# A change to a kernel

A Trainium2 kernel in raw Bass. Each change is traced through the code before it is run; then its result is given, and at the end why.

## The inputs

From the reference program:

~~~python
D_MODEL = 1024
BATCH = 1
SEQ = 128
DEPTH = 1
DEC_BATCH = 1
DEC_SEQ = 512
PAST_LEN = 256
GRID_W = 64
ATT_WIDTH = D_MODEL // 2
CONV_WIDTH = D_MODEL - ATT_WIDTH
HEAD_DIM = 64
N_ATT_HEADS = ATT_WIDTH // HEAD_DIM
CONV_K = 3
WIN_ROWS_MAX = 8
WIN_COLS = 16
COL_BLOCK = 16
KEY_SPAN = COL_BLOCK + WIN_COLS
N_COL_BLOCKS = GRID_W // COL_BLOCK
CTX_Q_BLOCK = 128
N_GROUPS = 4
EXPERTS_PER_GROUP = 4
N_EXPERTS = N_GROUPS * EXPERTS_PER_GROUP
TOP_K = 2
D_EXPERT = D_MODEL // 4
ALPHA = (2 * DEPTH) ** 0.25
BETA = (8 * DEPTH) ** -0.25
LN_EPS = 1e-5
NEG_INF = -1e30
kernel_name = "hybrid_natten_shortconv_hmoe_diffusion_step"
_drawn_inputs = setup_inputs
def setup_inputs(seed: int = 0) -> dict:
    key = jax.random.key(seed)
    ks = jax.random.split(key, 22)
    D = D_MODEL
    mix = ATT_WIDTH + CONV_WIDTH
    def nrm(k, shape, s):
        return s * jax.random.normal(k, shape, jnp.float32)
    return {
        "x_prompt": nrm(ks[0], (BATCH, SEQ, D), 1.0),
        "x_sample": nrm(ks[1], (DEC_BATCH, DEC_SEQ, D), 1.0),
        "cache_k": nrm(ks[2], (DEC_BATCH, DEPTH, N_ATT_HEADS, PAST_LEN, HEAD_DIM), 1.0),
        "cache_v": nrm(ks[3], (DEC_BATCH, DEPTH, N_ATT_HEADS, PAST_LEN, HEAD_DIM), 1.0),
        "c": nrm(ks[4], (DEC_BATCH, D), 1.0),
        "c_ctx": nrm(ks[5], (D,), 1.0),
        "w_ada": nrm(ks[6], (DEPTH, D, 6 * D), 0.5 * D ** -0.5),
        "b_ada": nrm(ks[7], (DEPTH, 6 * D), 0.02),
        "w_in": nrm(ks[8], (DEPTH, D, 3 * ATT_WIDTH + 3 * CONV_WIDTH), D ** -0.5),
        "conv_w": nrm(ks[9], (DEPTH, CONV_K, CONV_WIDTH), CONV_K ** -0.5),
        "rpb": nrm(ks[10], (DEPTH, N_ATT_HEADS, 2 * WIN_ROWS_MAX - 1, 2 * WIN_COLS - 1), 0.1),
        "w_out": nrm(ks[11], (DEPTH, mix, D), BETA * mix ** -0.5),
        "ln1_g": 1.0 + nrm(ks[12], (DEPTH, D), 0.02),
        "ln1_b": nrm(ks[13], (DEPTH, D), 0.02),
        "w_router_group": nrm(ks[14], (DEPTH, D, N_GROUPS), D ** -0.5),
        "b_router_group": nrm(ks[15], (DEPTH, N_GROUPS), 0.01),
        "w_router_expert": nrm(ks[16], (DEPTH, D, N_EXPERTS), D ** -0.5),
        "b_router_expert": nrm(ks[17], (DEPTH, N_EXPERTS), 0.01),
        "w_expert_in": nrm(ks[18], (DEPTH, N_EXPERTS, D, 2 * D_EXPERT), D ** -0.5),
        "w_expert_out": nrm(ks[19], (DEPTH, N_EXPERTS, D_EXPERT, D), BETA * D_EXPERT ** -0.5),
        "ln2_g": 1.0 + nrm(ks[20], (DEPTH, D), 0.02),
        "ln2_b": nrm(ks[21], (DEPTH, D), 0.02),
    }
def setup_inputs(seed=0):
    import zlib
    import numpy as np
    out = dict(_drawn_inputs(seed))
    spreads = {}
    factors = {'cache_k': 8.0,
     'cache_v': 6.845,
     'rpb': 64.0,
     'ln1_g': 2.789,
     'b_router_group': 159.06,
     'b_router_expert': 45.259,
     'ln2_g': 25.804,
     'ln2_b': 23.994,
     'ln1_b': 3.844}
    for name, (base, spread) in spreads.items():
        noise = np.random.default_rng([zlib.crc32(name.encode()), seed]).standard_normal(out[name].shape)
        drawn = base * np.exp(spread * noise) if base else spread * noise
        out[name] = __import__('jax').numpy.asarray(drawn.astype(out[name].dtype))
    for name, factor in factors.items():
        out[name] = (out[name] * factor).astype(out[name].dtype)
    return out
~~~

## The kernel

This version passes the check below. Parts that the changes do not touch are left out, as marked.

~~~python
import concourse.bass as bass
from concourse import mybir
from contextlib import ExitStack
def build(nc, ins, outs):
    fp32 = mybir.dt.float32
    fp32r = mybir.dt.float32r
    i32 = mybir.dt.int32
    ALU = mybir.AluOpType
    ACT = mybir.ActivationFunctionType
    AX = mybir.AxisListType
    NS = ins["x_sample"].shape[1]
    NP = ins["x_prompt"].shape[1]
    D = ins["x_sample"].shape[2]
    TOK = NS + NP
    P = 128
    KD = D // P
    NT = TOK // P
    TS = NS // P
    HEADS, PAST, DH = ins["cache_k"].shape[2:]
# ... lines 20 to 26 left out
    LOC = ROWS * SPAN
    NE = ins["w_expert_in"].shape[1]
    NG = 4
    EG = NE // NG
    DE = ins["w_expert_out"].shape[2]
    CH = 512
    HALF = TOK // 2
    ALPHA = 2.0 ** 0.25
    EPS = 1e-5
    CAP = P
    MORE = (2 * TOK) // CAP
# ... lines 38 to 45 left out
    UNI = 11600
    C_ID, C_TRI, C_MASK = 0, P, 2 * P
# ... lines 48 to 58 left out
    with ctx:
        def sb(name, shape, dt=fp32):
            return ctx.enter_context(nc.sbuf_tensor(name, shape, dt))
        def sem(name):
            return ctx.enter_context(nc.semaphore(name))
# ... lines 64 to 69 left out
        uni = sb("uni", [P, UNI])
# ... lines 71 to 82 left out
        PS = ctx.enter_context(nc.psum_tensor("PS", [P, 8, 512], fp32))
        ones = rows
        ident = const[:, C_ID:C_ID + P]
# ... lines 86 to 89 left out
        def dram(name, shape, dt=fp32):
            return nc.dram_tensor(name, shape, dt, kind="Internal").ap()
        def dap(t, offset, pattern):
            return bass.AP(tensor=t.tensor, offset=offset, ap=pattern)
# ... lines 94 to 102 left out
        x1 = x_nat
# ... lines 104 to 113 left out
        silu_t = uni[:, 9100:9100 + P]
        mod_row = uni[:, 9300:9300 + 2 * CH].rearrange("p (b n) -> p b n", b=2)
        cond = uni[:, 10340:10340 + 32 * KD].rearrange("p (k j) -> p k j", k=KD)
        stage = uni[:, 5200:5200 + 2 * AW].rearrange("p (b n) -> p b n", b=2)
        vblk = raw[:, 0, :].rearrange("p (j n) -> p j n", j=8)
        ctx_v = uni[:, 0:2 * AW].rearrange("p (j n) -> p j n", j=2)
        ck_T = uni[:, 2 * AW:2 * AW + HP * PAST].rearrange("p (m t) -> p m t", m=HP)
        bias_s = uni[:, 6224:6224 + 2 * 3 * LOC].rearrange("p (b a n) -> p b a n", b=2, a=3)
        prob = uni[:, 7760:7760 + 4 * 512].rearrange("p (b n) -> p b n", b=4)
        prob_T = [[uni[:, 9808:9808 + 512], uni[:, 10320:10320 + 512]], [uni[:, 2048:2048 + 512], uni[:, 10832:10832 + 512]]]
        NO_BIAS = 11344
        no_bias = uni[:, NO_BIAS:NO_BIAS + PAST]
        gate_a = raw[:, 1, 0:2 * D].rearrange("p (j d) -> p j d", j=2)
        lin_a = raw[:, 1, 2 * D:4 * D].rearrange("p (j d) -> p j d", j=2)
        lin_b = [uni[:, 0:D], uni[:, 2 * D:3 * D]]
        ln1_g = uni[:, 3 * D:4 * D]
        ln1_b = uni[:, 4 * D:5 * D]
        h2_rows = uni[:, 5200:5200 + 2 * D].rearrange("p (b d) -> p b d", b=2)
        ln_t = uni[:, 8 * D:10 * D].rearrange("p (b d) -> p b d", b=2)
        h2_T = uni[:, 10 * D:11 * D].rearrange("p (k t) -> p k t", k=KD)
        rt = uni[:, 9700:11264]
        slot_hot = uni[:, 8192:8192 + 2 * NT * P].rearrange("p (i s) -> p i s", i=2 * NT)
        chunk_ge = uni[:, 7248:7248 + 2 * NT * (NE + MORE + 1)].rearrange("p (i c) -> p i c", i=2 * NT)
        chunk_tok = uni[:, 7520:7520 + 2 * NT * (NE + MORE)].rearrange("p (i c) -> p i c", i=2 * NT)
        raw_o = uni[:, 0:2 * 2 * D].rearrange("p (b n) -> p b n", b=2)
        hg = uni[:, 4096:4096 + 2 * D].rearrange("p (b n) -> p b n", b=2)
        y_sb = uni[:, 6144:6144 + 2 * D].rearrange("p (b n) -> p b n", b=2)
        sil = uni[:, 8192:8192 + 3 * DE].rearrange("p (b n) -> p b n", b=3)
        list_s = uni[:, 9480:9480 + NE + MORE].bitcast(i32)
        slot_f = uni[:, 9510:9510 + 2 * NT].rearrange("p (c t) -> p c t", c=2)
        hgT_hi = act_hi[:, 0:2 * D].rearrange("p (b k t) -> p b k t", b=2, k=KD)
        hgT_lo = act_lo[:, 0:2 * D].rearrange("p (b k t) -> p b k t", b=2, k=KD)
        aT_hi = act_hi[:, 2 * D:2 * D + 4 * P].rearrange("p (b k t) -> p b k t", b=2, k=2)
        aT_lo = act_lo[:, 2 * D:2 * D + 4 * P].rearrange("p (b k t) -> p b k t", b=2, k=2)
        wo_hi = act_hi[:, 2560:2560 + 2 * D].rearrange("p (k n) -> p k n", k=2)
# ... lines 149 to 154 stand in the diff
        stat = small[:, 32:56].rearrange("p (b n) -> p b n", b=2)
        mv = small[:, 56:60].rearrange("p (b n) -> p b n", b=2)
        rstd = small[:, 60:62]
        std = small[:, 62:64]
        nbias = small[:, 64:66]
        eps = small[:, 66:67]
        w_ada, w_in, w_out = ins["w_ada"][0], ins["w_in"][0], ins["w_out"][0]
        we_in, we_out = ins["w_expert_in"][0], ins["w_expert_out"][0]
# ... lines 163 to 235 left out
        s_var = sem("variance_ready")
        s_std = sem("std_ready")
        s_nb = sem("norm_scale_ready")
# ... lines 239 to 241 left out
        s_x1 = sem("x1_ready")
# ... lines 243 to 272 left out
        s_over = sem("overflow_table_ready")
        s_ovw = sem("overflow_weights_loaded")
        s_ovc = sem("overflow_column_ready")
        s_ovg = sem("overflow_rows_gathered")
        s_ovs = sem("overflow_rows_stored")
        s_fv = sem("final_vectors_loaded")
        s_fy = [sem(f"final_rows_gathered_{n}") for n in range(NT)]
# ... lines 280 to 287 stand in the diff
        def raw_full(eng, c, h):
            eng.wait_ge(s_raw[SLOT[c]][h], 16 * NTH[c])
        def chunk_src(kind, i):
            w, col = (w_ada, ADA_COL[i]) if kind == "a" else (w_in, IN_ORDER[i]) if i < 6 else (w_out, i - 6)
            return w[:, col * CH:(col + 1) * CH].rearrange("(k p) n -> p k n", p=P)
        def raw_slot(b):
            return raw[:, b, :].rearrange("p (k n) -> p k n", k=KD)
        def w_slot(t, i):
            return t[:, i % 2, :].rearrange("p (k n) -> p k n", k=KD)
# ... lines 297 to 303 left out
        def w_used(eng, i):
            eng.wait_ge(s_acc, SUM0[i + 1])
        def overflow_chunks(eng):
            eng.wait_ge(s_over, 1)
            return eng.value_load(over_i[0:1, 0:1], min_val=0, max_val=MORE)
        def ada_bank(a):
            return 2 + a if a < 2 else 7 if a < 4 else 4 + a % 2
# ... lines 311 to 316 stand in the diff
            sp.dma_start(rows[96:104, :], ins["c"][0].rearrange("(k c) -> k c", c=P)).then_inc(s_small, 16)
            sp.dma_start(rows[104:112, :], ins["c_ctx"].rearrange("(k c) -> k c", c=P)).then_inc(s_small, 16)
            sp.dma_start(rows[0:48, :], ins["b_ada"][0].rearrange("(s c) -> s c", c=P)).then_inc(s_small, 16)
            sp.dma_start(rows[64:76, :], ins["conv_w"][0].rearrange("k (m c) -> (k m) c", c=P)).then_inc(s_small, 16)
            sp.dma_start(const[:, :], ins["const"]).then_inc(s_const, 16)
            def load_chunk(c):
                b, old = SLOT[c], LAST[c]
# ... lines 324 to 327 left out
            def mod_vector(dst, v, j):
                sp.dma_start(dst.rearrange("p (s c) -> p s c", s=KD),
                             dap(mod_dram, (v * KD * 2 + j) * P, [[0, P], [2 * P, KD], [1, P]])).then_inc(s_vec[j], 16)
            for c in STREAM[0:2]:
                load_chunk(c)
            sp.dma_start(x_nat[:, 0:TS, :], ins["x_sample"][0].rearrange("(t p) d -> p t d", p=P)).then_inc(s_x, 16)
            sp.dma_start(x_nat[:, TS, :], ins["x_prompt"][0]).then_inc(s_x, 16)
# ... lines 335 to 339 left out
            for n in range(NB):
                for j in range(2):
                    src = dap(v_dram, (j * 4 * GRID + KEY0[n]) * AW, [[GRID * AW, 4], [AW, SPAN], [1, AW]])
# ... lines 343 to 348 left out
            sp.dma_start(ln1_g, dap(ins["ln1_g"], 0, [[0, P], [1, D]])).then_inc(s_vec[1], 16)
            sp.dma_start(ln1_b, dap(ins["ln1_b"], 0, [[0, P], [1, D]])).then_inc(s_vec[1], 16)
# ... lines 351 to 355 left out
            sp.dma_start(x1[:, NT - 1, :], ins["x_prompt"][0]).then_inc(s_xr[1], 16)
            mod_vector(lin_b[1], 1, 1)
            mod_vector(lin_b[0], 1, 0)
            sp.dma_start(x1[:, 0:TS, :], ins["x_sample"][0].rearrange("(t p) d -> p t d", p=P)).then_inc(s_xr[0], 16)
            def expert_in(e, h):
                slot = e % 2
                if h == 0 or e < 2:
                    sp.wait_ge(s_wlo, e + E0 - 1)
                else:
                    sp.wait_ge(s_wlp, e - 1)
                if e == 1 and h == 0:
                    sp.wait_ge(s_h2, NT)
                src = we_in[e].rearrange("(k p) n -> p k n", p=P)
                sp.dma_start(raw_slot(slot)[:, 4 * h:4 * h + 4, :], src[:, 4 * h:4 * h + 4, :]).then_inc(s_raw[slot][h], 16)
            def expert_out(e):
                slot = e % 2
                if e == 0:
                    sp.wait_ge(s_h2, NT)
                    sp.wait_ge(s_x1, NT)
                elif e >= 2:
# ... lines 376 to 384 stand in the diff
                if e < NE:
                    expert_in(e, 0)
                if e >= 4:
                    expert_out(e - 2)
                if e < NE:
                    expert_in(e, 1)
            sp.wait_ge(s_wlo, E0 + NE - 1)
            sp.wait_ge(s_wlp, NE - 1)
            for j in range(2):
                sp.dma_start(fin_v[:, j, :].rearrange("p (s c) -> p s c", s=KD),
# ... lines 395 to 405 stand in the diff
            nc.gpsimd.memset(rows[:, :], 0.0).then_inc(s_rpz, 1)
            nc.gpsimd.memset(rp_pad, 0.0).then_inc(s_rpz, 1)
            nc.gpsimd.memset(eps, EPS).then_inc(s_rpz, 1)
            pool.wait_ge(s_rpz, 3)
            pool.wait_ge(s_rows, 1)
            nc.gpsimd.memset(ones[:, :], 1.0).then_inc(s_rpz, 1)
            raw_full(pool, ("a", 3), 1)
            pool.dma_start(rp_pad[0:HEADS * DR, RP0:RP0 + 2 * CB - 1],
                           ins["rpb"][0].rearrange("h r c -> (h r) c")).then_inc(s_rp, 16)
# ... lines 415 to 417 left out
            for h in range(HEADS):
                for a in range(3):
                    src = dap(rp_dram, h * DR * RPW + RP0 - CB + 8 * a, [[1, CB], [RPW, DR], [1, SPAN]])
                    pool.dma_start(bias_t[CB * h:CB * h + CB, a, :, :], src).then_inc(s_bt, 16)
            pool.dma_start(ck_nat.rearrange("p a (h d) -> p a h d", h=HEADS)[:, 0],
                           ins["cache_k"][0, 0][:, 0:P, :].rearrange("h t d -> t h d")).then_inc(s_ck, 16)
            pool.dma_start(ck_nat.rearrange("p a (h d) -> p a h d", h=HEADS)[:, 1],
                           ins["cache_k"][0, 0][:, P:2 * P, :].rearrange("h t d -> t h d")).then_inc(s_ck, 16)
            pool.dma_start(wr[:, :, 0:NG], ins["w_router_group"][0].rearrange("(k p) n -> p k n", p=P)).then_inc(s_wrl, 16)
            pool.dma_start(wr[:, :, NG:NG + NE], ins["w_router_expert"][0].rearrange("(k p) n -> p k n", p=P)).then_inc(s_wrl, 16)
            pool.dma_start(rb[:, 0:NG], dap(ins["b_router_group"], 0, [[0, P], [1, NG]])).then_inc(s_rb, 16)
            pool.dma_start(rb[:, NG:NG + NE], dap(ins["b_router_expert"], 0, [[0, P], [1, NE]])).then_inc(s_rb, 16)
# ... lines 430 to 432 left out
            def load_bias(g, a, last_use):
                if g >= 1:
                    pool.wait_ge(s_nm, 2 * (NB * (g - 1) + last_use) + 2)
                for side in range(2):
                    src = dap(bias_dram, (2 * g + side) * CB * 3 * TW + a * TW,
# ... lines 438 to 440 left out
            for j in range(2):
                pool.dma_start(ctx_v[:, j, :].rearrange("p (h d) -> p h d", h=HEADS),
                               ins["cache_v"][0, 0][:, j * P:(j + 1) * P, :].rearrange("h t d -> t h d")).then_inc(s_cv, 16)
# ... lines 444 to 452 left out
            for n, t in enumerate(T_ORDER):
                pool.wait_ge(s_xn, n + 1)
                nc.gpsimd.tensor_tensor(x1[:, t, :], x1[:, t, :], ln1_g, ALU.mult).then_inc(s_plc, 1)
# ... lines 456 to 458 left out
                nc.gpsimd.tensor_tensor(x1[:, t, :], x1[:, t, :], ln1_b, ALU.add).then_inc(s_x1, 1)
            pool.wait_ge(s_lc, 1)
            pool.wait_ge(s_x1, NT)
# ... lines 462 to 487 left out
                    pool.wait_ge(s_ovs, 16 * i + 16)
            for b in range(2):
                pool.wait_ge(s_yst[b], 16 * (NE // 2))
            pool.wait_ge(s_olo, NE)
            pool.wait_ge(s_slot, 1)
            def token_rows(n):
                t = T_ORDER[n]
# ... lines 495 to 520 stand in the diff
            nc.scalar.activation(silu_t[96:112, :], rows[96:112, :], ACT.Exp, scale=-1.0).then_inc(s_silu, 1)
            def split_hi(i, halves=(0, 1)):
                if halves[0] == 0 and i >= 2:
                    w_used(act, i - 2)
                for h in halves:
                    raw_full(act, ("w", i), h)
                    half = slice(h * 4 * CH, (h + 1) * 4 * CH)
                    nc.scalar.activation(w_hi[:, i % 2, half], raw[:, SLOT["w", i], half], ACT.Copy).then_inc(s_whi, 1)
            def mod_copy(a):
# ... lines 530 to 532 left out
                nc.scalar.activation(mod_row[:, a % 2, :], PS[:, ada_bank(a), :], ACT.Copy).then_inc(s_ar, 1)
            def modulate(k):
# ... lines 535 to 539 left out
                nc.scalar.activation(h_tmp[:, k % 2, 0:NS], PS[:, 4 + k % 2, :], ACT.Identity, bias=modc[:, k, 0:1],
                                     scale=modc[:, 8 + k, 0:1]).then_inc(s_h, 1)
                nc.scalar.activation(h_tmp[:, k % 2, NS:TOK], PS[:, 6, 0:NP], ACT.Identity,
                                     bias=modc[:, k, 1:2], scale=modc[:, 8 + k, 1:2]).then_inc(s_hp, 1)
# ... lines 544 to 557 left out
            def evac(i):
# ... lines 559 to 562 left out
                if w == 0:
                    nc.scalar.activation(conv_y[:, m, 1:1 + HALF], PS[:, b, 0:HALF], ACT.Copy)
                    nc.scalar.activation(conv_y[:, m, 1 + HALF:1 + NS], PS[:, b + 1, 0:NS - HALF], ACT.Copy)
                    nc.scalar.activation(conv_y[:, m, 2 + NS:2 + TOK], PS[:, b + 1, NS - HALF:HALF], ACT.Copy).then_inc(s_acc_a, 1)
                elif w == 4:
# ... lines 568 to 572 left out
                    nc.scalar.activation(qT[:, m, NS:TOK], PS[:, b + 1, NS - HALF:HALF], ACT.Copy,
                                         scale=DH ** -0.5).then_inc(s_acc_a, 1)
                elif w == 5:
                    nc.scalar.activation(kT[:, m, 0:HALF], PS[:, b, 0:HALF], ACT.Copy)
                    nc.scalar.activation(kT[:, m, HALF:TOK], PS[:, b + 1, 0:HALF], ACT.Copy).then_inc(s_acc_a, 1)
                else:
# ... lines 579 to 583 left out
                    nc.scalar.activation(stage[:, t % 2, :], PS[:, b, :], ACT.Copy).then_inc(s_acc_a, 1)
# ... lines 585 to 590 left out
            for w in range(6):
# ... lines 592 to 599 left out
                if w == 4:
                    act.wait_ge(s_mrow, 1)
                    nc.scalar.activation(cols[0:64, :], PS[0:64, 7, 0:P], ACT.Copy).then_inc(s_mrs, 1)
                    act.wait_ge(s_mrs, 1)
                    act.dma_start(mod_dram, cols[0:64, :]).then_inc(s_mrd, 16)
            def prompt_k():
                act.wait_ge(s_kp, 1)
                act.wait_ge(s_vout[1], 32)
                nc.scalar.activation(stage[:, 1, :], PS[:, 6, :], ACT.Copy).then_inc(s_kps, 1)
# ... lines 609 to 611 left out
            def conv_hi(m):
# ... lines 613 to 616 left out
                nc.scalar.activation(h_hi[:, 4 + m, NS:TOK], conv_o[:, m, 2 + NS:2 + TOK], ACT.Copy).then_inc(s_chi, 1)
            def exps(v, side):
# ... lines 619 to 622 left out
                if v < PAIRS:
                    nc.scalar.activation(prob[:, b, :], PS[:, bank, :], ACT.Exp, scale=-1.0,
                                         bias=nmax[:, v % 2, 4 * side:4 * side + 1],
                                         accum_out=rsum[:, v % 2, 4 * side:4 * side + 1]).then_inc(s_p, 1)
                else:
                    for j in range(4):
                        i = 4 * side + j
                        a = nc.scalar.activation(prob[:, b, j * P:(j + 1) * P], PS[:, bank, j * P:(j + 1) * P], ACT.Exp,
                                                 bias=nmax[:, v % 2, i:i + 1], accum_out=rsum[:, v % 2, i:i + 1])
                    a.then_inc(s_p, 1)
            def copy_pt(v):
# ... lines 634 to 636 left out
                if v % 2 == 0:
                    nc.scalar.activation(uni[:, 9808:9808 + 1024], PS[:, 4:6, :].rearrange("p a n -> p (a n)"), ACT.Copy).then_inc(s_pts, 1)
                else:
                    nc.scalar.activation(prob_T[1][0], PS[:, 4, :], ACT.Copy)
                    nc.scalar.activation(prob_T[1][1], PS[:, 5, :], ACT.Copy).then_inc(s_pts, 1)
            def mix_hi(g):
# ... lines 643 to 650 left out
                else:
                    nc.scalar.activation(h_hi[:, 0:HP, NS:TOK], src.rearrange("p (m t) -> p m t", m=HP), ACT.Copy).then_inc(s_mhi, 1)
# ... lines 653 to 667 left out
            def h2_copy(n):
# ... lines 669 to 674 left out
                nc.scalar.activation(h2_T[:, 4:8, :], PS[:, 5, :].rearrange("p (k t) -> p k t", k=4), ACT.Copy).then_inc(s_h2c, 1)
            def root(n):
                act.wait_ge(s_var, n + 1)
                nc.scalar.activation(std[:, n % 2:n % 2 + 1], mv[:, n % 2, 1:2], ACT.Sqrt, bias=eps).then_inc(s_std, 1)
            def normed(n):
                act.wait_ge(s_nb, n + 1)
                nc.scalar.activation(x1[:, T_ORDER[n], :], ln_t[:, n % 2, :], ACT.Identity, bias=nbias[:, n % 2:n % 2 + 1],
                                     scale=rstd[:, n % 2:n % 2 + 1]).then_inc(s_xn, 1)
# ... lines 683 to 688 left out
            def expert_whi(e, h):
# ... lines 690 to 696 left out
                nc.scalar.activation(w_hi[:, b, half], raw[:, b, half], ACT.Copy).then_inc((s_whi, s_whp)[h], 1)
            def expert_ohi(e):
# ... lines 699 to 702 left out
                nc.scalar.activation(wo_hi, raw_o[:, b, :].rearrange("p (k n) -> p k n", k=2), ACT.Copy).then_inc(s_ohi, 1)
            def gathered_hi(c, b):
# ... lines 705 to 707 left out
                nc.scalar.activation(hgT_hi[:, b, :, :], PS[:, 2:4, :].rearrange("p a (k t) -> p (a k) t", k=4),
                                     ACT.Copy).then_inc(s_ghi, 1)
            def half_tanh(c, b):
                act.wait_ge(s_hid, c + 1)
                nc.scalar.activation(sil[:, 0, :], PS[:, b, 0:DE], ACT.Tanh, scale=0.5).then_inc(s_ex, 1)
            def act_hi_copy(c, b):
                act.wait_ge(s_at, c + 1)
                nc.scalar.activation(aT_hi[:, b, :, :], PS[:, 4, 0:2 * P].rearrange("p (k t) -> p k t", k=2), ACT.Copy).then_inc(s_ahi, 1)
            def y_copy(c):
# ... lines 717 to 720 left out
                nc.scalar.activation(y_sb[:, b, :], PS[:, 6:8, :].rearrange("p a n -> p (a n)"), ACT.Copy).then_inc(s_ya, 1)
# ... lines 722 to 746 left out
            with act.If(more > 0):
                act.wait_ge(s_yst[1], 16 * (NE // 2))
                with act.Fori(0, more) as i:
# ... lines 750 to 758 left out
                    nc.scalar.activation(w_hi[:, 1, 0:4 * CH], raw[:, 1, 0:4 * CH], ACT.Copy).then_inc(s_whi, 1)
                    nc.scalar.activation(w_hi[:, 1, 4 * CH:8 * CH], raw[:, 1, 4 * CH:8 * CH], ACT.Copy).then_inc(s_whp, 1)
                    act.wait_ge(s_y, i + NE)
                    nc.scalar.activation(wo_hi, raw_o[:, 1, :].rearrange("p (k n) -> p k n", k=2), ACT.Copy).then_inc(s_ohi, 1)
                    gathered_hi(i + NE, 1)
                    half_tanh(i + NE, 1)
                    act_hi_copy(i + NE, 1)
                    act.wait_ge(s_y, i + (NE + 1))
                    nc.scalar.activation(y_sb[:, 1, :], PS[:, 6:8, :].rearrange("p a n -> p (a n)"), ACT.Copy).then_inc(s_ya, 1)
            def weight_rows(n):
# ... lines 769 to 774 stand in the diff
            for n in range(NT):
# ... lines 776 to 786 stand in the diff
            def link(ins_):
                chain[0] += 1
                ins_.then_inc(s_dv, 1)
                dve.wait_ge(s_dv, chain[0])
            V = nc.vector
            link(V.memset(cond[:, :, :], 0.0))
            dve.wait_ge(s_silu, 1)
            link(V.tensor_scalar(silu_t[96:112, :], silu_t[96:112, :], 1.0, None, ALU.add))
            link(V.reciprocal(silu_t[96:112, :], silu_t[96:112, :]))
            V.tensor_tensor(rows[96:112, :], rows[96:112, :], silu_t[96:112, :], ALU.mult).then_inc(s_silu, 1)
# ... lines 797 to 800 left out
            link(V.tensor_scalar(cols[:, 8:16], cols[:, 8:16], 1.0, None, ALU.add))
            def split_lo(i, halves=(0, 1)):
                for h in halves:
                    half = slice(h * 4 * CH, (h + 1) * 4 * CH)
                    dve.wait_ge(s_whi, 2 * i + h + 1)
                    V.tensor_tensor(w_lo[:, i % 2, half], raw[:, SLOT["w", i], half], w_hi[:, i % 2, half].bitcast(fp32),
                                    ALU.subtract).then_inc(s_wlo, 1)
            def mod_columns(u):
                dve.wait_ge(s_at0, 2 * u + 2)
                src = PS[:, 1 + 6 * u, 0:32].rearrange("p (v u s j) -> p v u s j", v=2, u=2, s=4)
                dst = modc[:, 0:16, :].rearrange("p (v u s) j -> p v u s j", v=2, u=2)
                bias = cols[:, 0:16].rearrange("p (v u s) -> p v u s", v=2, u=2)
                V.tensor_tensor(dst[:, :, u], src[:, :, u], bias[:, :, u].unsqueeze(3).to_broadcast([P, 2, 4, 2]),
                                ALU.add).then_inc(s_mod, 1)
            def round_h(k):
# ... lines 816 to 819 left out
                V.tensor_tensor(h_lo[:, k, :], h_tmp[:, k % 2, :], h_hi[:, k, :].bitcast(fp32), ALU.subtract).then_inc(s_hlo, 1)
# ... lines 821 to 838 left out
            for m in range(4):
# ... lines 840 to 844 left out
                V.tensor_tensor(conv_y[:, m, 2 + NS:2 + TOK], PS[:, b + 1, NS - HALF:HALF],
                                conv_y[:, m, 2 + NS:2 + TOK], ALU.mult).then_inc(s_acc_d, 1)
            dve.wait_ge(s_acc_d, 4)
            for m in range(4):
# ... lines 849 to 859 left out
                V.tensor_tensor(conv_o[:, m, 2 + NS:2 + TOK], PS[:, b + 1, NS - HALF:HALF],
                                conv_o[:, m, 2 + NS:2 + TOK], ALU.mult).then_inc(s_acc_d, 1)
            split_lo(4)
            dve.wait_ge(s_at0, NA)
            V.tensor_tensor(modc[:, 16:48, :], PS[:, 7, 0:64].rearrange("p (s j) -> p s j", j=2),
                            cols[:, 16:48].unsqueeze(2).to_broadcast([P, 32, 2]), ALU.add).then_inc(s_mod, 1)
# ... lines 866 to 872 left out
            def conv_lo(m):
                dve.wait_ge(s_chi, m + 1)
                V.tensor_tensor(h_lo[:, 4 + m, 0:NS], conv_o[:, m, 1:1 + NS], h_hi[:, 4 + m, 0:NS].bitcast(fp32), ALU.subtract)
                V.tensor_tensor(h_lo[:, 4 + m, NS:TOK], conv_o[:, m, 2 + NS:2 + TOK],
                                h_hi[:, 4 + m, NS:TOK].bitcast(fp32), ALU.subtract).then_inc(s_clo, 1)
# ... lines 878 to 903 left out
            def mix_lo(g):
# ... lines 905 to 913 left out
                else:
                    V.tensor_tensor(h_lo[:, 0:HP, NS:TOK], src.rearrange("p (m t) -> p m t", m=HP),
                                    h_hi[:, 0:HP, NS:TOK].bitcast(fp32), ALU.subtract).then_inc(s_mlo, 1)
# ... lines 917 to 933 left out
            def moments(t_, n):
                b = n % 2
                for j in range(2):
                    a = V.bn_stats(stat[:, b, 6 * j:6 * j + 6], t_[:, j * CH:(j + 1) * CH])
                link(a)
                V.bn_aggr(mv[:, b, :], stat[:, b, :]).then_inc(s_var, 1)
            def inverse(n):
                b = n % 2
                dve.wait_ge(s_std, n + 1)
                link(V.reciprocal(rstd[:, b:b + 1], std[:, b:b + 1]))
            def scaled(dst, src, n, g, b_):
                b = n % 2
                link(V.scalar_tensor_tensor(out=dst, in0=src, scalar=mv[:, b, 0:1], in1=g, op0=ALU.subtract, op1=ALU.mult))
                return V.scalar_tensor_tensor(out=dst, in0=dst, scalar=rstd[:, b:b + 1], in1=b_, op0=ALU.mult, op1=ALU.add)
            for n, t in enumerate(T_ORDER):
# ... lines 949 to 965 left out
                V.tensor_tensor(row, PS[:, b:b + 2, :].rearrange("p a n -> p (a n)"), gate_a[:, j, :], ALU.mult).then_inc(s_mor, 1)
# ... lines 967 to 970 left out
                V.tensor_scalar(nbias[:, n % 2:n % 2 + 1], mv[:, n % 2, 0:1], rstd[:, n % 2:n % 2 + 1], -1.0, ALU.mult,
                                ALU.mult).then_inc(s_nb, 1)
                scaled(h2_rows[:, n % 2, :], row, n, lin_a[:, j, :], lin_b[j]).then_inc(s_h2, 1)
            def expert_wlo(e, b, h):
# ... lines 975 to 979 left out
                V.tensor_tensor(w_lo[:, b, half], raw[:, b, half], w_hi[:, b, half].bitcast(fp32),
                                ALU.subtract).then_inc((s_wlo, s_wlp)[h], 1)
# ... lines 982 to 1018 left out
            V.tensor_tensor(d12, m2, m1, ALU.subtract).then_inc(s_one, 1)
# ... lines 1020 to 1024 left out
            V.tensor_tensor(OHS, OH1, OH2, ALU.add).then_inc(s_one, 1)
# ... lines 1026 to 1047 left out
            for i in range(4):
                dst, w = steps[(i + 1) % 2], 1 << i
# ... lines 1050 to 1089 left out
            def expert_olo(e, b):
                dve.wait_ge(s_ohi, e + 1)
                V.tensor_tensor(wo_lo, raw_o[:, b, :].rearrange("p (k n) -> p k n", k=2), wo_hi.bitcast(fp32),
                                ALU.subtract).then_inc(s_olo, 1)
            def gathered_lo(c, b):
                dve.wait_ge(s_ghi, c + 1)
                V.tensor_tensor(hgT_lo[:, b, :, :], PS[:, 2:4, :].rearrange("p a (k t) -> p (a k) t", k=4),
                                hgT_hi[:, b, :, :].bitcast(fp32), ALU.subtract).then_inc(s_glo, 1)
            def silu_times_up(c, b):
                dve.wait_ge(s_ex, c + 1)
                V.scalar_tensor_tensor(out=sil[:, 1, :], in0=sil[:, 0, :], scalar=1.0, in1=PS[:, b, 0:DE],
                                       op0=ALU.add, op1=ALU.mult).then_inc(s_sl, 1)
# ... lines 1102 to 1104 left out
                V.scalar_tensor_tensor(out=sil[:, 2, :], in0=sil[:, 1, :], scalar=0.5, in1=PS[:, b, DE:2 * DE],
                                       op0=ALU.mult, op1=ALU.mult).then_inc(s_sl, 1)
            def act_lo_sub(c, b):
                dve.wait_ge(s_ahi, c + 1)
                V.tensor_tensor(aT_lo[:, b, :, :], PS[:, 4, 0:2 * P].rearrange("p (k t) -> p k t", k=2),
                                aT_hi[:, b, :, :].bitcast(fp32), ALU.subtract).then_inc(s_alo, 1)
# ... lines 1111 to 1129 left out
                    expert_wlo(i + NE, 1, 0)
                    expert_wlo(i + NE, 1, 1)
                    expert_olo(i + NE, 1)
                    gathered_lo(i + NE, 1)
                    silu_times_up(i + NE, 1)
                    act_lo_sub(i + NE, 1)
            def add_rows(n):
                dve.wait_ge(s_fg, n + 1)
# ... lines 1138 to 1168 stand in the diff
            def three(out, lh, ll, rh, rl, first, last):
                T.matmul(out, lh, rh, start=first, stop=False)
                T.matmul(out, lh, rl, start=False, stop=False)
                return T.matmul(out, ll, rh, start=False, stop=last)
            pe.wait_ge(s_const, 16)
            pe.wait_ge(s_silu, 2)
            T.transpose(PS[:, 0, 0:P], rows[:, :], ident).then_inc(s_rows, 1)
            def ada(a):
# ... lines 1177 to 1179 left out
                for h in range(2):
                    raw_full(pe, ("a", a), h)
                    for g in range(4):
                        k = 4 * h + g
                        m = T.matmul(PS[32 * g:32 * g + 32, ada_bank(a), :], cond[:, k, :], raw_slot(b)[:, k, :],
                                     start=(h == 0), stop=(h == 1))
                    m.then_inc(s_ada, 1)
            def fold(a):
                pe.wait_ge(s_ar, 4 if a in (2, 3) else a + 1)
                for j in range(4):
                    s = 4 * ADA_COL[a] + j
                    out = PS[:, 1 if a < 2 else 7, 2 * (s % 16) if a < 4 else 2 * s - 32:][:, 0:2]
                    m = T.matmul(out, mod_row[:, a % 2, j * P:(j + 1) * P], sel, start=True, stop=True)
                m.then_inc(s_at0, 1)
            def turn_x(k):
                if k >= 2:
                    pe.wait_ge(s_h, k - 1)
                for t in range(TS):
                    T.transpose(PS[:, 4 + k % 2, t * P:(t + 1) * P], x_nat[:, t, k * P:(k + 1) * P], ident)
                if k >= 1:
                    pe.wait_ge(s_hp, k)
                T.transpose(PS[:, 6, 0:P], x_nat[:, TS, k * P:(k + 1) * P], ident).then_inc(s_xt, 1)
            def project(w, m, ks=range(KD)):
# ... lines 1203 to 1206 left out
                for k in ks:
# ... lines 1208 to 1218 left out
                    for h in range(2):
                        out = PS[:, 2 * (i % 2) + h, 0:HALF]
                        sl = slice(h * HALF, (h + 1) * HALF)
                        mm = T.matmul(out, b, h_hi[:, k, sl], start=False, stop=l)
                if l:
                    mm.then_inc(s_acc, 1)
# ... lines 1225 to 1243 left out
            def project_v(t):
# ... lines 1245 to 1248 left out
                for k in range(KD):
                    if t == 0 and k % 4 == 0:
                        pe.wait_ge(s_wlo, 6 + k // 4 + 1)
                    mm = three(PS[:, 2 * (i % 2), :], h_hi[:, k, ts], h_lo[:, k, ts], wh[:, k, :], wl[:, k, :], k == 0, k == KD - 1)
                mm.then_inc(s_acc, 1)
            for w in range(6):
                for m in range(NT if w == 3 else 4):
# ... lines 1256 to 1265 left out
                    if w == 5 and m == 1:
                        pe.wait_ge(s_mod, 3)
                        T.transpose(PS[0:64, 7, 0:P], modc[:, 16:48, :].rearrange("p s j -> p (s j)"), ident).then_inc(s_mrow, 1)
                if w == 4:
                    pe.wait_ge(s_ck, 32)
                    pe.wait_ge(s_ar, NA)
                    for m in range(HP):
                        for j in range(2):
                            mm = T.transpose(PS[:, 4 + m // 2, (2 * (m % 2) + j) * P:(2 * (m % 2) + j + 1) * P],
                                             ck_nat[:, j, m * P:(m + 1) * P], ident)
                    mm.then_inc(s_ckt, 1)
            def scores(v):
# ... lines 1278 to 1280 left out
                if v < PAIRS:
# ... lines 1282 to 1286 left out
                    for r in (0, DH):
                        q = qT[r:r + DH, g, n * P:(n + 1) * P]
                        mm = T.matmul(PS[:, bank + r // DH, LOC:LOC + PAST], q, ck_T[r:r + DH, g, :], start=True, stop=True)
                else:
                    for j in range(4):
                        for r in (0, DH):
                            mm = T.matmul(PS[:, bank + r // DH, j * P:(j + 1) * P], qT[r:r + DH, j, NS:TOK], kT[r:r + DH, j, NS:TOK],
                                          start=True, stop=True)
                mm.then_inc(s_s, 1)
            def turn(v):
                if v >= 1:
                    pe.wait_ge(s_pts, v)
                for side in range(2):
                    pe.wait_ge(s_pn, 2 * v + side + 1)
                    for j in range(4):
                        mm = T.transpose(PS[:, 4 + side, j * P:(j + 1) * P], prob[:, 2 * (v % 2) + side, j * P:(j + 1) * P],
                                         back if v < PAIRS else ident)
                mm.then_inc(s_pt, 1)
            def values(v):
# ... lines 1306 to 1308 left out
                if v < PAIRS:
# ... lines 1310 to 1312 left out
                    for j in range(4):
                        for side in range(2):
                            h, r = 2 * g + side, side * DH
                            vals = vblk[:, 2 * n + j, h * DH:(h + 1) * DH] if j < 2 else ctx_v[:, j - 2, h * DH:(h + 1) * DH]
                            mm = T.matmul(PS[r:r + DH, 6 + g % 2, n * P:(n + 1) * P], vals, prob_T[v % 2][side][:, j * P:(j + 1) * P],
                                          start=(j == 0), stop=(j == 3))
                else:
                    pe.wait_ge(s_mlo, HP - 1)
                    for j in range(4):
                        for side in range(2):
                            h, r = 2 * j + side, side * DH
                            mm = T.matmul(PS[r:r + DH, 6, j * P:(j + 1) * P], stage[:, 0, h * DH:(h + 1) * DH],
                                          prob_T[v % 2][side][:, j * P:(j + 1) * P], start=True, stop=True)
                mm.then_inc(s_o, 1)
# ... lines 1327 to 1331 left out
            for v in range(NV + 2):
                if v < NV:
                    scores(v)
                if v == 0:
                    for m in range(HP):
                        mm = T.transpose(PS[:, 6, m * P:(m + 1) * P], kT[:, m, NS:TOK], ident)
                    mm.then_inc(s_kp, 1)
# ... lines 1339 to 1342 left out
            def mix_out(n):
# ... lines 1344 to 1347 left out
                for c in range(2):
                    wh, wl = w_slot(w_hi, c), w_slot(w_lo, c)
                    for k in range(KD):
                        if n >= 1 and c == 1 and k == KD // 2:
                            turn_h2(n - 1)
                        mm = three(PS[:, 2 * (n % 2) + c, :], h_hi[:, k, ts], h_lo[:, k, ts], wh[:, k, :], wl[:, k, :],
                                   k == 0, k == KD - 1)
                mm.then_inc(s_mo, 1)
            def turn_h2(n):
# ... lines 1357 to 1359 left out
                for k in range(KD):
                    mm = T.transpose(PS[:, 4 + k // 4, (k % 4) * P:(k % 4 + 1) * P], h2_rows[:, n % 2, k * P:(k + 1) * P], ident)
                mm.then_inc(s_h2t, 1)
            def router(n):
                t = T_ORDER[n]
                pe.wait_ge(s_h2c, n + 1)
                for k in range(KD):
                    mm = T.matmul(PS[:, 6, t * (NG + NE):(t + 1) * (NG + NE)], h2_T[:, k, :], wr[:, k, :],
                                  start=(k == 0), stop=(k == KD - 1))
                mm.then_inc(s_lg, 1)
# ... lines 1370 to 1383 left out
            for s in range(NT):
                mm = T.matmul(PS[:, 7, (s + 1) * NE:(NT + 1) * NE], ones[:, :],
                              oh[:, s, :].unsqueeze(1).to_broadcast([P, NT - s, NE]), start=False, stop=(s == NT - 1))
            mm.then_inc(s_pos, 1)
            def turn_rows(c, b, over=False):
# ... lines 1389 to 1394 left out
                for k in range(KD):
                    mm = T.transpose(PS[:, 2 + k // 4, (k % 4) * P:(k % 4 + 1) * P], hg[:, b, k * P:(k + 1) * P], ident)
                mm.then_inc(s_hgt, 1)
            def up_half(c, b, h):
# ... lines 1399 to 1406 left out
                for k in range(4 * h, 4 * h + 4):
                    mm = three(PS[:, b, :], hgT_hi[:, b, k, :], hgT_lo[:, b, k, :], wh[:, k, :], wl[:, k, :], k == 0, k == KD - 1)
                if h == 1:
                    mm.then_inc(s_hid, 1)
            def down(c, b):
# ... lines 1412 to 1415 left out
                for h in range(2):
                    for k in range(2):
                        mm = three(PS[:, 6 + h, :], aT_hi[:, b, k, :], aT_lo[:, b, k, :], wo_hi[:, k, h * CH:(h + 1) * CH],
                                   wo_lo[:, k, h * CH:(h + 1) * CH], k == 0, k == 1)
                mm.then_inc(s_y, 1)
            def turn_act(c, b):
# ... lines 1422 to 1424 left out
                for k in range(2):
                    mm = T.transpose(PS[:, 4, k * P:(k + 1) * P], sil[:, 2, k * P:(k + 1) * P], ident)
                mm.then_inc(s_at, 1)
            for i in range(2 * NT):
                if i % NT == 0:
                    pe.wait_ge(s_hot, i // NT + 1)
                mm = T.matmul(PS[:, 5, 0:NE + MORE], slot_hot[:, i, :], chunk_tok[:, i, :], start=(i == 0), stop=(i == 2 * NT - 1))
            mm.then_inc(s_lt, 1)
# ... lines 1433 to 1442 left out
            turn_act(NE - 1, 1)
            down(NE - 1, 1)
            more = overflow_chunks(pe)
            with pe.If(more > 0):
                with pe.Fori(0, more) as i:
                    turn_rows(i + NE, 1, True)
                    up_half(i + NE, 1, 0)
# ... lines 1450 to 1455 stand in the diff
    ident = np.eye(P, dtype=np.float32)
    tri = np.triu(np.ones((P, P), np.float32), 1)
    k = np.arange(SPAN)[None, :]
    c = CB - 1 - (np.arange(P) % CB)[:, None]
    masks = []
    for kind in range(3):
        key = k + (32, 8, 0)[kind]
# ... lines 1463 to 1470 left out
    return np.concatenate([ident, tri, *masks, np.tile(row, (P, 1)), tok.astype(np.float32),
                           np.tile(iota, (P, 1)).astype(np.float32), ident[::-1],
                           np.tile(chunks, (P, 1)).astype(np.float32),
                           np.eye(P, dtype=np.float32).reshape(P, 4, 32)[:, :, 0:2].sum(1)], axis=1).astype(np.float32)
_INS = ["x_prompt", "x_sample", "cache_k", "cache_v", "c", "c_ctx", "w_ada", "b_ada", "w_in", "conv_w", "rpb", "w_out",
        "ln1_g", "ln1_b", "w_router_group", "b_router_group", "w_router_expert", "b_router_expert", "w_expert_in",
        "w_expert_out", "ln2_g", "ln2_b"]
_OUTS = [("y_prompt", (1, 128, 1024)), ("y_sample", (1, 512, 1024)), ("new_k", (1, 1, 8, 128, 64)),
         ("new_v", (1, 1, 8, 128, 64))]
def kernel(**inputs):
# ... lines 1481 to 1485 left out
    arrays, ins, outs = {}, {}, {}
# ... lines 1487 to 1489 left out
    for name in _INS + ["const"]:
        a = arrays[f"in_{name}"]
        ins[name] = nc.dram_tensor(f"in_{name}", a.shape, _mybir.dt.from_np(a.dtype), kind="ExternalInput").ap()
    for name, shape in _OUTS:
        outs[name] = nc.dram_tensor(f"out_{name}", shape, _mybir.dt.float32, kind="ExternalOutput").ap()
# ... lines 1495 to 1497 left out
~~~

## The check

Each version is built for the chip and then run in the instruction-level simulator with its race detector on. The run must end, and the outputs must be finite and agree with the reference within bounds. A version can fail by a data race, a semaphore race, a deadlock, NaN or inf, wrong values, a read of memory that it has not written, or a refusal by the build. The simulator fills memory that was never written with NaN and refuses most reads of bytes that still belong to an earlier tile.

## Change 1, to the kernel above

~~~diff
--- before.py
+++ after.py
@@ -149,6 +149,7 @@
         wo_lo = act_lo[:, 2560:2560 + 2 * D].rearrange("p (k n) -> p k n", k=2)
         fin_v = raw[:, 0, :].rearrange("p (a d) -> p a d", a=4)
         fin_y = uni[:, 0:NT * 2 * D].rearrange("p (n a d) -> p n a d", n=NT, a=2)
+        alpha_id = uni[:, 10240:10240 + P]
         nmax = small[:, 68:84].rearrange("p (b n) -> p b n", b=2)
         rsum = small[:, 8:24].rearrange("p (b n) -> p b n", b=2)
         rinv = small[:, 84:100].rearrange("p (b n) -> p b n", b=2)
@@ -280,8 +281,10 @@
         s_fg = sem("first_rows_weighted")
         s_fs = sem("rows_summed")
         s_fm = sem("rows_gated")
-        s_fn = sem("final_rows_normed")
-        s_fw = sem("final_rows_times_gain")
+        s_aid = sem("alpha_identity_ready")
+        s_fz = sem("final_rows_with_residual")
+        s_fu = sem("final_rows_times_gain")
+        s_pre = sem("outputs_filled_with_shift")
         s_fin = [sem(f"final_tile_{n}_ready") for n in range(NT)]
         s_done = sem("outputs_stored")
         block = ctx.enter_context(nc.Block())
@@ -311,6 +314,8 @@
         T_ORDER = [NT - 1] + list(range(NT - 1))
         def cond_of(t):
             return 1 if t == NT - 1 else 0
+        def out_rows(t):
+            return outs["y_prompt"][0] if t == NT - 1 else outs["y_sample"][0][t * P:(t + 1) * P, :]
         @block.sync
         def _(sp):
             sp.wait_ge(s_rpz, 1)
@@ -376,9 +381,12 @@
                     sp.wait_ge(s_olo, e - 1)
                 sp.dma_start(raw_o[:, slot, :].rearrange("p (k n) -> p k n", k=2),
                              we_out[e].rearrange("(k p) n -> p k n", p=P)).then_inc(s_rawo[slot], 16)
-            for e in range(2):
-                expert_in(e, 0)
-                expert_in(e, 1)
+            expert_in(0, 0)
+            expert_in(0, 1)
+            for t in T_ORDER[:-1]:
+                sp.dma_start(out_rows(t), dap(ins["ln2_b"], 0, [[0, P], [1, D]])).then_inc(s_pre, 16)
+            expert_in(1, 0)
+            expert_in(1, 1)
             for e in range(2):
                 expert_out(e)
             for e in range(2, NE + 2):
@@ -395,11 +403,12 @@
                              dap(mod_dram, (3 * KD * 2 + j) * P, [[0, P], [2 * P, KD], [1, P]])).then_inc(s_fv, 16)
             sp.dma_start(fin_v[:, 2, :], dap(ins["ln2_g"], 0, [[0, P], [1, D]])).then_inc(s_fv, 16)
             sp.dma_start(fin_v[:, 3, :], dap(ins["ln2_b"], 0, [[0, P], [1, D]])).then_inc(s_fv, 16)
-            for n, t in enumerate(T_ORDER):
-                sp.wait_ge(s_fin[n], 1)
-                dst = outs["y_prompt"][0] if t == NT - 1 else outs["y_sample"][0][t * P:(t + 1) * P, :]
-                sp.dma_start(dst, x1[:, t, :]).then_inc(s_done, 16)
-            sp.wait_ge(s_done, 16 * NT)
+            for h in range(2):
+                sp.wait_ge(s_fin[NT - 1], h + 1)
+                cut_ = slice(h * CH, (h + 1) * CH)
+                sp.dma_start(out_rows(T_ORDER[-1])[:, cut_], fin_y[:, NT - 1, 1, cut_]).then_inc(s_done, 16)
+            sp.wait_ge(s_pre, 16 * (NT - 1))
+            sp.wait_ge(s_done, 16 * (NT + 1))
             sp.wait_ge(s_cache, 32)
         @block.gpsimd
         def _(pool):
@@ -495,26 +504,12 @@
                 for c in range(2):
                     pool.indirect_dma_start(fin_y[:, n, c, :], None, y_dram,
                                             bass.IndirectOffsetOnAxis(ap=slot_i[:, c, t:t + 1], axis=0)).then_inc(s_fy[n], 16)
-            def gate_rows(n):
-                pool.wait_ge(s_fs, n + 1)
-                if n == 0:
-                    pool.wait_ge(s_fv, 64)
-                y1 = fin_y[:, n, 0, :]
-                nc.gpsimd.tensor_tensor(y1, y1, fin_v[:, cond_of(T_ORDER[n]), :], ALU.mult).then_inc(s_fm, 1)
-            def add_shift(n):
-                pool.wait_ge(s_fw, n)
-                xt = x1[:, T_ORDER[n], :]
-                nc.gpsimd.tensor_tensor(xt, xt, fin_v[:, 3, :], ALU.add).then_inc(s_fin[n], 1)
-            token_rows(0)
-            token_rows(1)
-            token_rows(2)
             for n in range(NT):
-                gate_rows(n)
-                if n + 3 < NT:
-                    token_rows(n + 3)
-                if n >= 3:
-                    add_shift(n - 2)
-            add_shift(NT - 2)
+                token_rows(n)
+            pool.wait_ge(s_pre, 16 * (NT - 1))
+            for n, t in enumerate(T_ORDER[:-1]):
+                pool.wait_ge(s_fin[n], 1)
+                pool.dma_start(out_rows(t), fin_y[:, n, 1, :], accum_op=ALU.add).then_inc(s_done, 16)
         @block.scalar
         def _(act):
             act.wait_ge(s_small, 64)
@@ -769,6 +764,11 @@
                 act.wait_ge(s_fy[n], 32)
                 y1 = fin_y[:, n, 0, :]
                 nc.scalar.activation(y1, y1, ACT.Copy, scale=gates[:, 0, T_ORDER[n]:T_ORDER[n] + 1]).then_inc(s_fg, 1)
+            def scaled_rows(n):
+                act.wait_ge(s_fu, n + 1)
+                u = fin_y[:, n, 1, :]
+                b = (NT + n) % 2
+                nc.scalar.activation(u, u, ACT.Copy, scale=rstd[:, b:b + 1]).then_inc(s_fin[n], 1)
             act.wait_ge(s_slot, 1)
             weight_rows(0)
             weight_rows(1)
@@ -776,11 +776,8 @@
                 if n + 2 < NT:
                     weight_rows(n + 2)
                 root(NT + n)
-                if 1 <= n < NT - 1:
-                    act.wait_ge(s_nb, NT + n)
-                    b = (NT + n) % 2
-                    xt = x1[:, T_ORDER[n], :]
-                    nc.scalar.activation(xt, xt, ACT.Identity, bias=nbias[:, b:b + 1], scale=rstd[:, b:b + 1]).then_inc(s_fn, 1)
+                if n < NT - 1:
+                    scaled_rows(n)
         @block.vector
         def _(dve):
             chain = [0]
@@ -1138,31 +1135,44 @@
                 y1, y2 = fin_y[:, n, 0, :], fin_y[:, n, 1, :]
                 V.scalar_tensor_tensor(out=y1, in0=y2, scalar=gates[:, 1, T_ORDER[n]:T_ORDER[n] + 1], in1=y1,
                                        op0=ALU.mult, op1=ALU.add).then_inc(s_fs, 1)
-            def residual(n):
-                dve.wait_ge(s_fm, n + 1)
-                xt = x1[:, T_ORDER[n], :]
-                link(V.scalar_tensor_tensor(out=xt, in0=xt, scalar=ALPHA, in1=fin_y[:, n, 0, :], op0=ALU.mult, op1=ALU.add))
-                moments(xt, NT + n)
+            def gate_rows(n):
+                dve.wait_ge(s_fs, n + 1)
+                y1 = fin_y[:, n, 0, :]
+                V.tensor_tensor(y1, y1, fin_v[:, cond_of(T_ORDER[n]), :], ALU.mult).then_inc(s_fm, 1)
+            def sums(n):
+                b = (NT + n) % 2
+                dve.wait_ge(s_fz, n + 1)
+                for j in range(2):
+                    a = V.bn_stats(stat[:, b, 6 * j:6 * j + 6], PS[:, 2 * (n % 3) + j, :])
+                link(a)
+                V.bn_aggr(mv[:, b, :], stat[:, b, :]).then_inc(s_var, 1)
+            def centred(n):
+                b = (NT + n) % 2
+                z = PS[:, 2 * (n % 3):2 * (n % 3) + 2, :].rearrange("p a n -> p (a n)")
+                for h in range(2 if n == NT - 1 else 1):
+                    c = slice(h * CH, (h + 1) * CH) if n == NT - 1 else slice(0, D)
+                    u = fin_y[:, n, 1, c]
+                    a = V.scalar_tensor_tensor(out=u, in0=z[:, c], scalar=mv[:, b, 0:1], in1=fin_v[:, 2, c],
+                                               op0=ALU.subtract, op1=ALU.mult)
+                    if n < NT - 1:
+                        a.then_inc(s_fu, 1)
+                    else:
+                        link(a)
+                        V.scalar_tensor_tensor(out=u, in0=u, scalar=rstd[:, b:b + 1], in1=fin_v[:, 3, c], op0=ALU.mult,
+                                               op1=ALU.add).then_inc(s_fin[n], 1)
+            V.tensor_scalar(alpha_id, ident, ALPHA, None, ALU.mult).then_inc(s_aid, 1)
             dve.wait_ge(s_fv, 64)
-            dve.wait_ge(s_x1, NT)
-            for n in range(NT + 2):
+            add_rows(0)
+            for n in range(NT + 1):
                 if n < NT:
-                    add_rows(n)
-                if 1 <= n <= NT:
-                    residual(n - 1)
-                    if 1 <= n - 1 < NT - 1:
-                        i = NT + n - 1
-                        inverse(i)
-                        V.tensor_scalar(nbias[:, i % 2:i % 2 + 1], mv[:, i % 2, 0:1], rstd[:, i % 2:i % 2 + 1], -1.0, ALU.mult,
-                                        ALU.mult).then_inc(s_nb, 1)
-                if n >= 2:
-                    xt = x1[:, T_ORDER[n - 2], :]
-                    if n - 2 in (0, NT - 1):
-                        inverse(NT + n - 2)
-                        scaled(xt, xt, NT + n - 2, fin_v[:, 2, :], fin_v[:, 3, :]).then_inc(s_fin[n - 2], 1)
-                    else:
-                        dve.wait_ge(s_fn, n - 2)
-                        V.tensor_tensor(xt, xt, fin_v[:, 2, :], ALU.mult).then_inc(s_fw, 1)
+                    gate_rows(n)
+                if n >= 1:
+                    sums(n - 1)
+                if n + 1 < NT:
+                    add_rows(n + 1)
+                if n >= 1:
+                    inverse(NT + n - 1)
+                    centred(n - 1)
         @block.tensor
         def _(pe):
             T = nc.tensor
@@ -1450,6 +1460,24 @@
                     up_half(i + NE, 1, 1)
                     turn_act(i + NE, 1)
                     down(i + NE, 1)
+            def residual(n):
+                if n >= 3:
+                    pe.wait_ge(s_fu, n - 2)
+                for h in range(2):
+                    T.matmul(PS[:, 2 * (n % 3) + h, :], alpha_id, x1[:, T_ORDER[n], h * CH:(h + 1) * CH], start=True, stop=False)
+            def gated(n):
+                pe.wait_ge(s_fm, n + 1)
+                for h in range(2):
+                    mm = T.matmul(PS[:, 2 * (n % 3) + h, :], ident, fin_y[:, n, 0, h * CH:(h + 1) * CH], start=False, stop=True)
+                mm.then_inc(s_fz, 1)
+            pe.wait_ge(s_aid, 1)
+            pe.wait_ge(s_x1, NT)
+            for n in range(3):
+                residual(n)
+            for n in range(NT):
+                gated(n)
+                if 1 <= n and n + 2 < NT:
+                    residual(n + 2)
 def constants():
     import numpy as np
     P, NE, CAP, NT, MORE, SPAN, CB, NS = 128, 16, 128, 5, 10, 32, 16, 8
~~~

### Trace

1. Hunks in order.
   - `alpha_id` is added at `uni[:, 10240:10368]`.
   - `s_fn` and `s_fw` go. `s_aid`, `s_fz`, `s_fu` and `s_pre` arrive.
   - `out_rows(t)` names an output tile.
   - SP fills four output tiles with `ln2_b` (`s_pre`), between expert 0 and expert 1 loads.
   - SP's tail stores only the last tile, in two halves (`s_fin[4]`, `s_done`).
   - Pool issues all five `token_rows`, then four accumulating DMAs. Its gate and shift work is removed.
   - ACT gets `scaled_rows` in place of the bias-and-scale normalisation into `x1`.
   - DVE gets `gate_rows`, `sums`, `centred` and the `alpha_id` write.
   - PE gets `residual` and `gated` on banks 0 to 5.

2. Space. With NT=5 and D=1024, `fin_y` is columns 0 to 10239, so `alpha_id` starts just after it and ends at 10368, inside `UNI = 11600`. The columns earlier belonged, among others, to `h2_T` (10240:11264) and `rt` (9700:11264). Does a reader remain? `h2_T` feeds PE's `router`, long before the experts. `rt` serves the routing, which the DVE code prints ahead of the expert helpers, and the new write comes last on DVE. The definitions of `gates`, `slot_i` and `over_i` are left out, so their absence from 10240:10368 cannot be confirmed. No printed line places them there.

3. Moved gathers. Previously `token_rows(3)` and `(4)` followed `s_fs`. Now they follow `s_yst`, `s_olo`, `s_slot` and the per-trip `s_ovs` wait. They write 6144:8192 and 8192:10240, over `y_sb` (6144:8192), `sil` (8192:8960), `list_s` (9480) and `slot_f` (9510).
   - `y_sb`: `pool.wait_ge(s_yst[b], 16 * (NE // 2))` covers both slots' stores. Overflow stores are covered by `s_ovs`.
   - `sil`: a stored row needs `s_ya`, which needs `down`, which needs the activation transpose that reads `sil[:, 2]`. Hence all `sil` readers have finished.
   - `list_s` served the gathers whose rows were already computed.
   - Could `over_i` lie in this range and be read late by PE? The old `token_rows` waits did not order PE's `value_load` after `down(NE-1)` either, so such a placement would already have raced. Nothing becomes newly exposed on PE, and ACT and DVE loads of it are in unprinted surroundings.

4. PSUM takeover. PE writes banks 0 to 5 after its overflow block. Bank b holds hidden rows read by ACT `half_tanh` and DVE `silu_times_up`. Banks 2 and 3 hold gathered rows, and bank 4 holds transposed activations. PE's own waits in `down` are left out, but PE also executes `pe.wait_ge(s_aid, 1)`. That increment comes from the DVE instruction after every DVE expert operation, overflow included. DVE is a strict FIFO. ACT's reads precede `s_ex`, `s_ghi` and `s_ahi`, on which those DVE operations waited. All readers of banks 0 to 5 are therefore finished. `y_copy` reads 6 and 7, which remain untouched.

5. Accumulation. `residual(n)` uses `start=True` on banks 2*(n%3)+h with 512 fp32 columns, exactly one bank, and `gated(n)` follows with `start=False, stop=True`. The Trainium skill's PSUM page says `start`'s clearing covers one bank only in the written quadrants, so open groups 0, 1, 2 in banks 0/1, 2/3, 4/5 do not disturb each other. The operands `alpha_id`, `ident`, `x1`, `fin_y` are all fp32 in SBUF. Since `alpha_id` is symmetric, the transpose of the stationary operand changes nothing, and the sum is ALPHA*x1 + gated row. `pe.wait_ge(s_x1, NT)` replaces the removed DVE wait.

6. Bank reuse. `residual(3)` comes after `gated(1)`, waits `s_fu` 1, and takes banks 0/1. `s_fu` 1 is `centred(0)`, later on DVE than `sums(0)`. `residual(4)` comes after `gated(2)`, waits `s_fu` 2, and takes banks 2/3 once `centred(1)` is finished. Both are the right tiles, so no bank collision arises.

7. Trips by hand.
   - DVE start: `add_rows(0)`. n=0: `gate_rows(0)` (`s_fm`=1), `add_rows(1)`.
   - DVE n=1: `gate_rows(1)`, `sums(0)` waits `s_fz` 1, `add_rows(2)` waits `s_fg` 3, then inverse and `centred(0)` (`s_fu`=1).
   - ACT: `weight_rows(0..2)`, `root(5)` waits `s_var` 6 from `sums(0)`, then `scaled_rows(0)` waits `s_fu` 1. `s_fg` 3 was raised before `root(5)`.
   - DVE n=2: `gate_rows(2)`, `sums(1)` needs `s_fz` 2. PE raises that in `gated(1)`, before blocking for `residual(3)`. `add_rows(3)` needs `weight_rows(3)`, which ACT issues after `scaled_rows(0)`.
   - DVE n=3: `sums(2)` needs `gated(2)`, behind `residual(3)`, whose `s_fu` 1 is already up.
   - DVE n=5: `sums(4)`, `inverse(9)`, `centred(4)`. ACT's last trip only takes the root.
   The question of a cycle closes, as each wait points to an earlier trip or an earlier stage of the same trip.

8. Statistics buffers. `b = (NT + n) % 2`. `bn_stats` reads 512 PSUM columns, and `link(a)` sits before `bn_aggr`. Could `inverse(NT+n)` replace `rstd[b]` while ACT `scaled_rows(n-2)` reads it? It waits for `s_std` NT+n+1 from `root(NT+n)`, which follows `scaled_rows(n-2)` in ACT's strict FIFO. `mv[b]` is used after the `s_std` round trip, so the aggregate is visible to `centred`, and the next writer is behind a DVE wait in `link(a)` that covers those reads.

9. `centred` operands: one PSUM input `z` spanning two banks, one SBUF input `fin_v[:, 2]`, and a [P,1] SBUF scalar. That respects the single-PSUM-input rule. Output `fin_y[:, n, 1]` held y2, last read by `add_rows(n)`, whose `s_fs` is waited by `gate_rows(n)`. `dve.wait_ge(s_fv, 64)` precedes every `fin_v` use. For n=4, `link(a)` separates the two steps, and each half adds one to `s_fin[4]`.

10. Output values. For n<4 the row is (z-mean)*gain, then ACT multiplies by `rstd`, and the DMA adds it to the `ln2_b` already in DRAM. That equals the old formula. `T_ORDER[:-1]` is [4,0,1,2], and tile 3 is stored whole by SP with the shift added on DVE. No tile is missed or doubled.

11. The accumulate. The skill's DMA page restricts accumulation to the GpSimd queue and demands that the earlier writer's semaphore be awaited. `pool.dma_start(..., accum_op=ALU.add)` fits the first. `pool.wait_ge(s_pre, 16 * (NT - 1))` waits 64, the full total of four fills, so no partial count can satisfy it. `s_fin[n]` orders ACT's write before the read. Each destination element is named once.

12. Counts at the end. `s_done` gets 4*16 from Pool plus 2*16 from SP, 96, matching `16 * (NT + 1)`. `s_fm`, `s_fz` reach 5 and `s_fu` reaches 4, and no wait asks more. `s_nb` now ends at NT, and its late wait is gone. The semaphore total grows by two; it cannot be formed from the printed lines.

13. Weighing. The riskiest new access is the accumulating DMA onto prefilled output, closed by the `s_pre` wait of 64; next is the earlier gather over `y_sb` and `sil`, closed by `s_yst` and `s_ovs`. What stays open is unprinted placement of small tensors around `alpha_id`. No printed line yields a fault, so the forecast is that the version passes.

Verdict before the run: it passes the check (chance of passing: 83 in 100).

### Result

The version failed with a semaphore race.

~~~text
SemaphoreRace: SP (I-271) increments semaphore 232:outputs_stored from 64 to 80 and is not ordered after Pool (I-5680)'s wait for it >= 64, which can be met by Pool (I-581) (incremented it to 16), Pool (I-583) (incremented it to 32), Pool (I-585) (incremented it to 48), Pool (I-587) (incremented it to 64) and also by Pool (I-583) (incremented it to 32), Pool (I-585) (incremented it to 48), Pool (I-587) (incremented it to 64) and this update: on hardware the wait may pass after either.
~~~

## Trying a fix

The message sets SP's I-271, which takes `s_done` (`outputs_stored`) from 64 to 80, against a Pool wait, I-5680, for at least 64. Pool's I-581, I-583, I-585 and I-587 are the four accumulating DMAs, 4 * 16 = 64. No printed Pool line waits on `s_done`, so I-5680 is likely a wait for Pool's own DMAs, left out or added at the end. Change 1 made Pool's `accum_op` line share `s_done` with SP's half-tile stores. Nothing orders those stores after Pool's wait or after all four accumulates, so three accumulates and one store also give 64. A repair must give that count one source. A semaphore of Pool's own does so without serialising the stores; SP then waits for 64 there and for 32 on `s_done`.

~~~diff
--- before.py
+++ after.py
@@ -288,4 +288,5 @@
         s_fin = [sem(f"final_tile_{n}_ready") for n in range(NT)]
         s_done = sem("outputs_stored")
+        s_sum = sem("outputs_accumulated")
         block = ctx.enter_context(nc.Block())
         def raw_full(eng, c, h):
@@ -409,5 +410,6 @@
                 sp.dma_start(out_rows(T_ORDER[-1])[:, cut_], fin_y[:, NT - 1, 1, cut_]).then_inc(s_done, 16)
             sp.wait_ge(s_pre, 16 * (NT - 1))
-            sp.wait_ge(s_done, 16 * (NT + 1))
+            sp.wait_ge(s_sum, 16 * (NT - 1))
+            sp.wait_ge(s_done, 32)
             sp.wait_ge(s_cache, 32)
         @block.gpsimd
@@ -510,5 +512,5 @@
             for n, t in enumerate(T_ORDER[:-1]):
                 pool.wait_ge(s_fin[n], 1)
-                pool.dma_start(out_rows(t), fin_y[:, n, 1, :], accum_op=ALU.add).then_inc(s_done, 16)
+                pool.dma_start(out_rows(t), fin_y[:, n, 1, :], accum_op=ALU.add).then_inc(s_sum, 16)
         @block.scalar
         def _(act):
~~~

Only Pool's four accumulates raise `s_sum`, so a wait for 64 needs all of them; only SP's two half stores raise `s_done`, which ends at 32. SP still waits for both totals, for the four fills and for the cache. The patch needs one more semaphore; the message numbers `outputs_stored` 232, which likely leaves room below 256. A numeric or ordering fault that the race hid remains possible, though the printed waits show none. Chance of passing: 88 in 100.

The patched version passed the check.

The pass confirms that giving Pool's accumulates `s_sum` and leaving SP's halves on `s_done` removes the race; the patched version was not run on a chip. It cures the fault: each total has one source. It adds no order between stores and gives up only one more semaphore. The origin of Pool's wait, and the room below 256, were guesses, marked "likely".

## Why change 1 failed

The message reports a breach of the rule for a wait for at least a count: an increment that the wait did not count must be ordered after the wait or after the increments it counted. SP's stores are ordered after neither. Before the change, SP alone raised `s_done`, and its printed wait asked for the full total.

Chip harm is unclear: Pool could pass early, but no printed Pool access follows and SP still demands all 96. What follows the unprinted wait is not shown (not run).

The trace in hindsight. Step 12 went wrong. It wrote "`s_done` gets 4*16 from Pool plus 2*16 from SP, 96, matching `16 * (NT + 1)`" and closed on the sum. It assumed that a full total at SP's wait settles the semaphore, and did not ask whether any smaller threshold on Pool could be met by a mixture.

The printed code showed the warning: all `s_done` increments and its only printed wait stood on SP, and the change moved four increments to Pool. The 64 wait itself is not printed.

Step 11 covered `s_pre` and `s_fin[n]` but not the store's own completion semaphore. Step 13 repeats the omission: it names the placement of small tensors as what stays open and forecasts a pass. These recounted numbers hold: 64 for `s_pre`, 5 for `s_fm` and `s_fz`, 4 for `s_fu`, and two more semaphores in the failing version. The patched version has one more again.

To carry over. When a change lets another engine raise a semaphore, check every wait on it: each increment that the wait does not count must be ordered after the wait or after the increments that it counts. Giving each engine its own semaphore is one way to meet this. A correct final total does not protect a lower wait on one engine, including one that the source does not show.
